# A change to a kernel

A Trainium2 kernel in Tile. Each change is traced through the code before it is run; then its result is given, and at the end why.

## The inputs

From the reference program:

~~~python
D_MODEL = 1024
BATCH = 1
SEQ = 256
DEPTH = 2
RET_HEADS = 4
RET_DK = 256
RET_DV = 512
RET_CHUNK = 128
MLA_HEADS = 8
MLA_NOPE = 128
MLA_ROPE = 64
MLA_V = 128
MLA_Q_RANK = 256
MLA_KV_RANK = 256
ATTN_Q_BLOCK = 128
MOBA_HEADS = 16
MOBA_DH = D_MODEL // MOBA_HEADS
MOBA_BLOCK = 256
MOBA_TOPK = 3
MOBA_Q_CHUNK = 32
ROPE_THETA = 10000.0
LN_EPS = 1e-5
RMS_EPS = 1e-6
NEG = -1e30
DN_ALPHA = (2.0 * DEPTH) ** 0.25
DN_BETA = (8.0 * DEPTH) ** -0.25
N_EVEN = (DEPTH + 1) // 2
N_ODD = DEPTH // 2
RET_W = RET_HEADS * RET_DV
MLA_W = MLA_HEADS * MLA_V
MOBA_W = MOBA_HEADS * MOBA_DH
EVEN_SPLITS = (RET_HEADS * RET_DK, RET_HEADS * RET_DK, RET_W, RET_W,
               MLA_Q_RANK, MLA_KV_RANK, MLA_ROPE, MLA_W)
EVEN_IN = sum(EVEN_SPLITS)
ODD_SPLITS = (MOBA_W, MOBA_W, MOBA_W, MOBA_W)
ODD_IN = sum(ODD_SPLITS)
kernel_name = "hybrid_retention_mla_moba_deepnorm"
_drawn_inputs = setup_inputs
def setup_inputs(seed: int = 0) -> dict:
    key = jax.random.key(seed)
    ks = jax.random.split(key, 16)
    f32 = jnp.float32
    nrm = lambda k, shape, fan_in, gain=1.0: jax.random.normal(k, shape, f32) * (gain * fan_in ** -0.5)
    x = jax.random.normal(ks[0], (BATCH, SEQ, D_MODEL), f32)
    offs = jax.random.randint(ks[1], (BATCH, 1), 0, 1024, dtype=jnp.int32)
    positions = (offs + jnp.arange(SEQ, dtype=jnp.int32)[None, :]).astype(jnp.int32)
    return {
        "x": x,
        "positions": positions,
        "w_in_even": nrm(ks[2], (N_EVEN, D_MODEL, EVEN_IN), D_MODEL),
        "q_norm_even": 1.0 + 0.02 * jax.random.normal(ks[3], (N_EVEN, MLA_Q_RANK), f32),
        "w_uq_even": nrm(ks[4], (N_EVEN, MLA_Q_RANK, MLA_HEADS * (MLA_NOPE + MLA_ROPE)), MLA_Q_RANK),
        "kv_norm_even": 1.0 + 0.02 * jax.random.normal(ks[5], (N_EVEN, MLA_KV_RANK), f32),
        "w_ukv_even": nrm(ks[6], (N_EVEN, MLA_KV_RANK, MLA_HEADS * (MLA_NOPE + MLA_V)), MLA_KV_RANK),
        "w_out_even": nrm(ks[7], (N_EVEN, RET_W + MLA_W, D_MODEL), RET_W + MLA_W, DN_BETA),
        "w_in_odd": nrm(ks[8], (N_ODD, D_MODEL, ODD_IN), D_MODEL),
        "w_out_odd": nrm(ks[9], (N_ODD, MOBA_W, D_MODEL), MOBA_W, DN_BETA),
        "ln_g": 1.0 + 0.02 * jax.random.normal(ks[10], (DEPTH, D_MODEL), f32),
        "ln_b": 0.02 * jax.random.normal(ks[11], (DEPTH, D_MODEL), f32),
    }
def setup_inputs(seed=0):
    import zlib
    import numpy as np
    out = dict(_drawn_inputs(seed))
    spreads = {}
    factors = {'q_norm_even': 8.0, 'w_uq_even': 2.955, 'kv_norm_even': 8.0}
    for name, (base, spread) in spreads.items():
        noise = np.random.default_rng([zlib.crc32(name.encode()), seed]).standard_normal(out[name].shape)
        drawn = base * np.exp(spread * noise) if base else spread * noise
        out[name] = __import__('jax').numpy.asarray(drawn.astype(out[name].dtype))
    for name, factor in factors.items():
        out[name] = (out[name] * factor).astype(out[name].dtype)
    return out
~~~

## The kernel

This version passes the check below. Parts that the changes do not touch are left out, as marked.

~~~python
import math
from contextlib import ExitStack
import numpy as np
import concourse.bass as bass
import concourse.tile as tile
from concourse import mybir
from concourse._compat import with_exitstack
F32 = mybir.dt.float32
F32R = mybir.dt.float32r
BF16 = mybir.dt.bfloat16
I32 = mybir.dt.int32
AF = mybir.ActivationFunctionType
OP = mybir.AluOpType
AX = mybir.AxisListType
P = 128
S = 256
NT = S // P
DM = 1024
KD = DM // P
RH, RDK, RDV = 4, 256, 512
MH, MN, MR, MV = 8, 128, 64, 128
CH, CD = 16, 64
LN_EPS = 1e-5
RMS_EPS = 1e-6
ALPHA = 4.0 ** 0.25
# ... lines 26 to 32 stand in the diff
CPT = 3, 3, 4, 5
MRG = 1, 2, 2, 6
CSC = 3, 3, 3, 3
CAV = 4, 4, 4, 1
MSC = 2, 2, 2, 2
MPT = 5, 4, 3, 3
MAV = 3, 1, 3, 3
# ... lines 40 to 100 stand in the diff
    parts, n = [], 0
    def add(name, a):
        nonlocal n
        CST[name] = (n, n + a.shape[1])
        n += a.shape[1]
        parts.append(np.asarray(a, np.float32))
    i = np.arange(P)
    add("ident", np.eye(P))
    add("mask", np.concatenate([np.zeros((P, P)), np.where(i[None, :] <= i[:, None], 0.0, -1e30)], 1))
    inv_r = np.float32(1.0) / np.power(np.float32(THETA), np.linspace(0.0, 1.0, RDK // 2, dtype=np.float32))
    add("inv_r", inv_r.astype(np.float32)[:, None])
    d = np.arange(0, MR, 2, dtype=np.float32) / np.float32(MR)
    inv = np.float32(1.0) / np.power(np.float32(THETA), d)
    add("inv", np.broadcast_to(inv.astype(np.float32)[None, :], (P, MR // 2)))
    q = np.arange(S)
    for h in range(RH):
        rel = (q[None, :] - i[:, None]).astype(np.float64)
        lg = math.log(1.0 - 2.0 ** (-5.0 - h))
        DEC.append(np.where(rel >= 0, np.exp(lg * np.maximum(rel, 0.0)), 0.0) * RDK ** -0.5)
    for name, width in (("gq", 2), ("gkv", 2), ("posn", NT), ("pos", S)):
        CST[name] = (n, n + width)
        n += width
    return np.ascontiguousarray(np.concatenate(parts, 1)), n
# ... lines 124 to 130 stand in the diff
    even = ctx.enter_context(ExitStack())
# ... lines 132 to 138 stand in the diff
        nc.tensor.matmul(o, ca(a[0]), cb(b[0]), start=start, stop=False, skip_group_check=True)
        nc.tensor.matmul(o, ca(a[1]), cb(b[0]), start=False, stop=False, skip_group_check=True)
        state["mm"] = nc.tensor.matmul(o, ca(a[0]), cb(b[1]), start=False, stop=stop, skip_group_check=True)
    def split_to(hi, lo, src):
        done = nc.scalar.activation(hi, src, AF.Copy)
        nc.vector.tensor_tensor(lo, src, hi.bitcast(F32), op=OP.subtract)
        return done
    def split(src, shape, name, pool=None, tag=None, bufs=1):
        pool = pool or wk
        tag = tag or name
        hi = pool.tile(shape, F32R, name=name + "_h", tag=tag + "_h", bufs=bufs)
# ... lines 150 to 164 stand in the diff
        return ks, [t.rearrange("p (k c) -> p k c", c=len(cols)) for t in wsplit(raw, n, tags)]
    def wsplit(raw, n, tags):
        if not tags:
            return split(raw, [P, n], "w", wp, "w", WBUFS)
        hi, lo = [wk.tile([P, n], F32R, name="w_" + t, tag=t) for t in tags]
# ... lines 170 to 178 stand in the diff
                continue
            try:
                with tc.issue_after(state["mm"].ins):
                    wait = next(entry[1])
            except StopIteration:
                todo.remove(entry)
                continue
            entry[0] = state["tick"] + (wait or 1)
            if wait:
                return
    def until(ready):
        while not ready():
            tick()
# ... lines 192 to 197 left out
    idle = wk.tile([P, 512], BF16, name="idle", tag="sd")
    nc.vector.memset(idle, 0.0)
    pidle = at("pidle")
    for _ in range(WARM):
        nc.tensor.matmul(pidle, idle[:, :P], idle, start=True, stop=True)
    xT_hi = cp.tile([P, KD, S], F32R, name="xT_hi")
    xT_lo = cp.tile([P, KD, S], F32R, name="xT_lo")
# ... lines 205 to 211 stand in the diff
    ident = cc("ident")
    mask = cc("mask")
    gqn, gkvn = cc("gq"), cc("gkv")
    posn_i, pos_i = cc("posn").bitcast(I32), cc("pos").bitcast(I32)
    pm = [[(pp, at)[j](f"pm{t}{j}") for j in range(2)] for t in range(NT)]
    xn = [cp.tile([P, DM], F32, name=f"xn{t}") for t in range(NT)]
    homes = [None] * 4 + [n + e for n in ("rqk", "mqk", "rv") for e in ("_h", "_l")]
    first = [fetch("m", 0 if i == 1 else S, homes[i]) for i in range(KD + 1)]
    for i, (raw, n, ks, cols) in enumerate(first):
# ... lines 221 to 230 stand in the diff
            for t in range(NT):
                mm3(pm[t][j][:, :288], x_rows(k), wv, lambda z: z[:, t * P:(t + 1) * P],
                    lambda z: z[:, i2 * 288:(i2 + 1) * 288], start=k == 0, stop=k == KD - 1)
    H2 = MR // 2
# ... lines 235 to 240 left out
    ang = wk.tile([P, 2 * S], F32, name="ang", tag="rot_a")[:, :na]
    rounds = wk.tile([P, 2 * S], F32, name="rounds", tag="rot_b")[:, :na]
    nc.vector.tensor_copy(posn, posn_i)
    for t in range(NT):
        nc.vector.tensor_scalar(ang[:, S + t * H2:S + (t + 1) * H2], cc("inv"), posn[:, t:t + 1], None, op0=OP.mult)
# ... lines 246 to 265 left out
        nc.scalar.activation(cos, za, AF.Sin, bias=halfpi, scale=-1.0)
    def rope(src, t, nt, nh, dst, tag=None):
# ... lines 268 to 271 left out
        nc.vector.tensor_tensor(v(dst, H2), v(src, H2), c4, op=OP.mult)
        s4 = sinn[:, t:t + nt, :, :].rearrange("p t a d -> p t (a d)")[:, :, None, :].to_broadcast([P, nt, nh, MR])
        nc.vector.tensor_tensor(v(b, MR), v(src, MR), s4, op=OP.mult)
        bv, dv = [z.rearrange("p (n a d) -> p n a d", a=2, d=H2) for z in (b, dst)]
        nc.vector.tensor_tensor(dv, dv, bv[:, :, ::-1, :], op=OP.add)
    def transposed(srcs, n, hi, lo):
        for d in range(0, n, 2):
            pt = at("pt")
            pv = pt.rearrange("p (k s) -> p k s", k=2)
            for t in range(NT):
                for k in range(2):
                    nc.tensor.transpose(pv[:, k, t * P:(t + 1) * P], srcs[t][:, (d + k) * P:(d + k + 1) * P], ident)
# ... lines 284 to 289 stand in the diff
            for t in range(NT):
                junk = wk.tile([P, 256], F32, name="junk", tag="og")
                nc.scalar.activation(junk, pm[t][j][:, :256], AF.Square, accum_out=r[:, t:t + 1])
            nc.vector.tensor_scalar(r, r, 1.0 / 256, RMS_EPS, op0=OP.mult, op1=OP.add)
            rs = wk.tile([P, NT], F32, name=f"rrms{j}")
            nc.gpsimd.tensor_tensor(rs, r, mhalf, op=OP.pow)
            nt = wk.tile([P, NT, 256], F32, name="latn", tag="rT_h", bufs=2)
            latn = [nt[:, t, :] for t in range(NT)]
            for t in range(NT):
                nc.scalar.activation(latn[t], pm[t][j][:, :256], AF.Copy, scale=rs[:, t:t + 1])
            lat.append((latn, g))
        mks = []
        for t in range(NT):
            mk = wk.tile([P, MR], F32, name="mk", tag="mk", bufs=2)
# ... lines 304 to 308 left out
        for j in range(2):
# ... lines 310 to 315 left out
            hi, lo = [z[:, 2 * j:2 * j + 2, :] for z in both]
            for k in range(2):
                nc.scalar.activation(hi[:, k, :], pv[:, k, :], AF.Copy, scale=g[:, k:k + 1])
                nc.vector.scalar_tensor_tensor(lo[:, k, :], pv[:, k, :], g[:, k:k + 1],
                                               hi[:, k, :].bitcast(F32), op0=OP.mult, op1=OP.subtract)
            lat[j] = (hi, lo)
        kds = []
        for t in range(NT):
            kd = wk.tile([P, 2, MR], F32, name="kd", tag="kd", bufs=2)
            rope(mks[t], t, 1, 1, kd[:, 0, :])
            nc.vector.tensor_copy(kd[:, 1, :], kd[:, 0, :])
            kds.append(kd)
        yield LAT2
        pk = at("pk")
        for t in range(NT):
# ... lines 331 to 341 stand in the diff
                done += 1
            tick()
    def blockT_proj(name, o):
        ov = o.rearrange("p (c s) -> p c s", c=2)
        for _ in range(2):
            ks, wv = load(name)
            for i, k in enumerate(ks):
                for c in range(2):
                    mm3(ov[:, c, :], wv, x_rows(k), lambda z: z[:, i, c * P:(c + 1) * P], lambda z: z,
                        start=k == 0 and c == 0, stop=k == KD - 1)
            tick()
    def gate(src, shape, name, bufs):
        s = wk.tile(shape, F32, name=name, tag=name, bufs=bufs)
        nc.scalar.activation(s, src, AF.Tanh, scale=0.5)
        nc.vector.scalar_tensor_tensor(s, s, 1.0, src, op0=OP.add, op1=OP.mult)
        return s
    def rstd_of(stats, eps, half):
        mv = wk.tile([P, 2], F32, name="mv", tag="mv", bufs=4)
        nc.vector.bn_aggr(mv, stats)
        r = wk.tile([P, 2], F32, name="rstd", tag="rstd", bufs=4)
        sc = 4.0 if half else 1.0
        nc.vector.tensor_scalar(r[:, 1:2], mv[:, 1:2], eps, sc, op0=OP.add, op1=OP.mult)
        nc.gpsimd.tensor_tensor(r[:, 0:1], r[:, 1:2], mhalf[:, :1], op=OP.pow)
# ... lines 365 to 371 stand in the diff
            ks, wv = load("qk")
            for i, k in enumerate(ks):
                for c in range(4):
                    mm3(v4[c // 2][:, c % 2, :], wv, x_rows(k), lambda z: z[:, i, c * P:(c + 1) * P],
# ... lines 376 to 381 stand in the diff
            b = wk.tile([P, 2, S], F32, name="rot_b", tag="rot_b")
            nc.vector.tensor_tensor(a, p, cosr[:, None, :].to_broadcast([P, 2, S]), op=OP.mult)
            nc.vector.tensor_tensor(b, p, sinr, op=OP.mult)
            nc.vector.tensor_tensor(a, a, b[:, ::-1, :], op=OP.add)
# ... lines 386 to 435 stand in the diff
        vl = wk.tile([P, NT, RDV], F32R, name="rv_l", tag="rv_l")
# ... lines 437 to 447 stand in the diff
        nm = wk.tile([P, 2, nh], F32, name=tag + "_m", tag=tag + "_m", bufs=3)
        sm = wk.tile([P, 2, nh], F32, name=tag + "_s", tag=tag + "_s", bufs=3)
# ... lines 450 to 456 stand in the diff
                nc.scalar.activation(prob[:, j, a:b], neg[:, :b - a], AF.Exp, bias=nm[:, i, j:j + 1], scale=-1.0,
                                     accum_out=sm[:, i, j:j + 1])
        rinv = wk.tile([P, 2, nh], F32, name=tag + "_i", tag=tag + "_i", bufs=3)
        nc.vector.tensor_scalar(sm, sm, 2.0, None, op0=OP.mult)
        nc.vector.reciprocal(rinv, sm)
        for j in range(nh):
            for i, (a, b) in enumerate(parts):
                nc.scalar.activation(prob[:, j, a:b], prob[:, j, a:b], AF.Copy, scale=rinv[:, i, j:j + 1])
        return prob
    def causal_scores(o, q, k):
        for t, a, n in ((0, 0, P), (1, P, S)):
            mm3(o[:, a:a + n], q, k, lambda y: y[:, t * P:(t + 1) * P], lambda y: y[:, :n], start=t == 0)
    def paired_scores(o, q, k, start):
        for t, c, n in ((0, 0, P), (1, P, S)):
            for i, (x, y) in enumerate(((0, 0), (1, 0), (0, 1))):
# ... lines 472 to 483 left out
    def rotary_queries():
        _, wv = load("uqr")
        pr = [pp("pr") for t in range(NT)]
        for t in range(NT):
            for k in range(2):
                mm3(pr[t], lat[0], wv, lambda z: z[:, k, t * P:(t + 1) * P], lambda z: z[:, k, :],
                    start=k == 0, stop=k == 1)
        qr = []
        for t in range(NT):
            z = wk.tile([P, MH * MR], F32, name="qr", tag="ro", bufs=2)
            rope(pr[t], t, 1, MH, z, "rot_b")
            qr.append(z)
        hi, lo = [wk.tile([P, MH // 2, S], F32R, name="qpe_" + e) for e in "hl"]
        lat.append((hi, lo))
        def later():
            while 3 not in catT:
                yield 0
            transposed(qr, MH // 2, hi, lo)
            got_qpe.append(1)
            yield 1
# ... lines 504 to 509 stand in the diff
        sg = gate(pg, [P, 512], "mgate", 1)
        both = [wk.tile([P, 4, S], F32R, name="mqk_" + e, tag="mqk_" + e) for e in "hl"]
        def nope(wv, l, n):
            pn = pp("pn")
            pv = pn.rearrange("p (a s) -> p a s", a=2)
            for k in range(2):
                for a in range(2):
                    mm3(pv[:, a, :], wv, l, lambda z: z[:, k, a * P:(a + 1) * P], lambda z: z[:, k, :],
                        start=k == 0 and a == 0, stop=k == 1)
            hi, lo = [z[:, 2 * n:2 * n + 2, :] for z in both]
            split_to(hi, lo, pv)
            return hi, lo
        _, uq = load("uq")
        qn = nope(uq, qlat, 0)
        tick()
        _, ukv = load("ukv")
# ... lines 526 to 533 left out
        def attend():
            while not got_qpe:
                yield 0
            sc = [at("sc") for a in range(2)]
            for a in range(2):
                causal_scores(sc[a], [z[:, a, :] for z in qn], [z[:, a, :] for z in kn])
            paired_scores(sc, [z[:, p, :] for z in qpe], kpe, False)
            prob = softmax(sc, (MN + MR) ** -0.5, "msm", 1)
            yield MPT[p]
            pTs = [prob_T(prob, a, "pT", 2) for a in range(2)]
            yield MAV[p]
            po = at("pom")
            pov = po.rearrange("p (a s) -> p a s", a=2)
            for a in range(2):
                av(pov[:, a, :], pTs[a], v, slice(a * P, (a + 1) * P), start=a == 0)
            og = wk.tile([P, 2, S], F32, name="mog", tag="og")
            nc.vector.tensor_tensor(og, pov, sg.rearrange("p (a s) -> p a s", a=2), op=OP.mult)
# ... lines 551 to 556 stand in the diff
        acc = [[(a, b, (pp if a % 512 == 0 else at)("acc")) for a, b in pieces[t]] for t in range(NT)]
        def part(n, wv, t, cols=None):
            for a, b, o in [cols] if cols else acc[t]:
                mm3(o[:, :b - a], src[ks[n]], wv, lambda z: z[:, t * P:(t + 1) * P],
                    lambda z: z[:, 0, a:b], start=n == 0, stop=n == len(ks) - 1)
        n0 = len(ks) - last
        early = [load(name)[1] for _ in range(3)]
        for t in range(NT):
            for n in range(3):
                until(lambda: ks[n] in src)
                part(n, early[n], t)
                tick()
        for n in range(3, n0):
            _, wv = load(name)
# ... lines 571 to 574 left out
        held = [load(name, spare[i] if i < len(spare) else None)[1] for i in range(last)]
        ahead = [(n, load(n)) for n in nxt]
        for cols in acc[0]:
# ... lines 578 to 583 left out
        for cols in acc[1]:
# ... lines 585 to 589 left out
    def layer_norm(y, acc, alpha, g, b, square, after):
# ... lines 591 to 610 left out
        else:
            st = wk.tile([P, n, 6], F32, name="lst", tag="lst", bufs=2)
# ... lines 613 to 618 left out
        for sl in parts[:2]:
            nc.vector.scalar_tensor_tensor(y[:, sl], y[:, sl], mv[:, 0:1], g[:, sl], op0=OP.subtract, op1=OP.mult)
        for j, sl in enumerate(parts):
            if j > 1:
                nc.vector.scalar_tensor_tensor(y[:, sl], y[:, sl], mv[:, 0:1], g[:, sl], op0=OP.subtract, op1=OP.mult)
            state["normed"] = nc.vector.scalar_tensor_tensor(y[:, sl], y[:, sl], r[:, 0:1], b[:, sl],
                                                             op0=OP.mult, op1=OP.add)
            if after:
                after(j, sl)
    def affine_rows(layer, tags):
        pair = []
        for src, tag in zip((lng, lnb), tags):
            tl = wk.tile([P, DM], F32, name=f"{tag}_ln{layer}", tag=tag)
            nc.scalar.dma_start(tl, bass.AP(tensor=src.tensor, offset=src.offset + layer * DM, ap=[[0, P], [1, DM]]))
# ... lines 633 to 656 stand in the diff
            pt = at("pt")
            pv = pt.rearrange("p (k s) -> p k s", k=4)
            for i in range(4):
                nc.tensor.transpose(pv[:, i, :], xn[t][:, (d + i) * P:(d + i + 1) * P], ident)
            sl = (slice(None), slice(d, d + 4), slice(t * P, (t + 1) * P))
            state["turned"] = split_to(xT_hi[sl], xT_lo[sl], pv)
# ... lines 663 to 669 stand in the diff
    oT = {}
    cost = wk.tile([P, S], F32, name="cost")
    sint = wk.tile([P, 2, S], F32, name="sint")
    four = wk.tile([P, 2, NT, 4, H2], F32, name="four")
    for e, z in enumerate((cosn, sinn[:, :, 0, :])):
        nc.vector.tensor_copy(four[:, e], z[:, :, None, :].to_broadcast([P, NT, 4, H2]))
    def tables():
        pt = at("pt")
# ... lines 678 to 681 left out
        nc.scalar.activation(cost, pt[:, :S], AF.Copy)
# ... lines 683 to 693 left out
    def attend_odd(q, qT, kT, v, got):
        st = {}
        def first():
# ... lines 697 to 703 left out
        def third():
            for d in range(2):
                po = at("poc")
# ... lines 707 to 724 left out
    for i in range(2):
        vs.append([pp("pvo") for t in range(NT)])
    def value_chunk(i, wv, ks, t):
        for j, k in enumerate(ks):
            mm3(vs[i][t], x_rows(k), wv, lambda z: z[:, t * P:(t + 1) * P], lambda z: z[:, j, :],
                start=k == 0, stop=k == KD - 1)
    for t in range(NT):
        for n, (_, (ks, wv)) in enumerate(held):
            if turns and n == len(held) - 1:
                turns.pop(0)()
                turns.pop(0)()
            value_chunk(n // 4, wv, ks, t)
    tables()
    values = []
# ... lines 739 to 747 stand in the diff
    for i in range(2):
        hi, lo = [wk.tile([P, NT, 512], F32R, name=f"cv{i}_{e}") for e in "hl"]
        for t in range(NT):
            split_to(hi[:, t, :], lo[:, t, :], vs[i][t])
# ... lines 752 to 758 stand in the diff
        nc.vector.tensor_tensor(a, pv, cost[:, None, :].to_broadcast([P, 2, S]), op=OP.mult)
        nc.vector.tensor_tensor(b, pv, sint, op=OP.mult)
        nc.vector.tensor_tensor(a, a, b[:, ::-1, :], op=OP.add)
        return split(a, [P, 2, S], f"c{n}", bufs=2)
    for q in range(4):
        got = {}
# ... lines 765 to 771 stand in the diff
            (nc.sync, nc.scalar, nc.sync)[j].dma_start(out[t * P:(t + 1) * P, cols], xn[t][:, cols])
        if t == 0:
            state.pop("normed")
# ... lines 775 to 787 stand in the diff
def kernel(x, positions, w_in_even, q_norm_even, w_uq_even, kv_norm_even, w_ukv_even,
           w_out_even, w_in_odd, w_out_odd, ln_g, ln_b):
    import concourse.bacc as bacc
    from concourse.bass_utils import run_bass_kernel_spmd
    A = np.asarray
    mats = {"in0": A(w_in_even)[0], "uq": A(w_uq_even)[0], "ukv": A(w_ukv_even)[0], "out0": A(w_out_even)[0],
            "in1": A(w_in_odd)[0], "out1": A(w_out_odd)[0]}
    xs = A(x)[0]
    pos = np.ascontiguousarray(A(positions)[0], np.int32).view(np.float32)
    arrays = {
# ... lines 798 to 815 stand in the diff
~~~

## The check

Each version is built for the chip and then run in the instruction-level simulator with its race detector on. The run must end, and the outputs must be finite and agree with the reference within bounds. A version can fail by a data race, a semaphore race, a deadlock, NaN or inf, wrong values, a read of memory that it has not written, or a refusal by the build. The simulator fills memory that was never written with NaN and refuses most reads of bytes that still belong to an earlier tile. Tile gives a tile its slot at its first write; tiles of one tag take their slots in the order in which the code first writes them, while other ready work may be reordered; a deadlock over slots is found when the kernel is built.

## Change 1, to the kernel above

~~~diff
--- before.py
+++ after.py
@@ -26,7 +26,8 @@
 THETA = 10000.0
 MAGIC = 12582912.0
 PI_HI = 3.1415925
-WBUFS = 6
+WBUFS = 5
+RAWN = 3
 TAIL = 5
 HOLD = 5
 SCO = 6, 4, 5, 8
@@ -40,61 +41,62 @@
 VAL = 1, 2, 1, 1
 LAT1, LAT2, QR = 5, 1, 7
 WARM = 9
+RATE = 11
+RAWS = tuple(f"r{i}" for i in range(RAWN + 4))
+WRAWS = RAWS[RAWN:]
 OFF = np.cumsum([0, 1024, 1024, 2048, 2048, 256, 256, 64, 1024])
 O_RQ, O_RK, O_RV, O_RG, O_MQ, O_MKV, O_MKR, O_MG = [int(v) for v in OFF[:8]]
 def _r(a, n):
     return list(range(a, a + n))
 def _plan():
-    units = []
+    units = {}
+    def chunk(name, mat, ks, cols):
+        units.setdefault(name, []).append((mat, ks, cols))
     def block(name, mat, cols, ks=_r(0, KD)):
         n = DM // len(cols)
         for i in range(0, len(ks), n):
-            units.append((name, mat, ks[i:i + n], cols))
+            chunk(name, mat, ks[i:i + n], cols)
     mcols = _r(O_MQ, 256) + _r(O_MKR, 32), _r(O_MKV, 256) + _r(O_MKR + 32, 32)
     for k in range(KD):
         for cols in mcols if k == 0 else (mcols[0] + mcols[1],):
-            units.append(("m", "in0", [k], cols))
-    assert len(units) == KD + 1
+            chunk("m", "in0", [k], cols)
     order = []
     for r in range(RH):
-        order += _r(4 * r, 4) + _r(16 + 2 * r, 2) if r < RH - 1 else _r(16 + 2 * r, 2) + _r(4 * r, 4)
-    def even_head(h, mid=None):
+        order += _r(4 * r, 4) + _r(16 + 2 * r, 2) if r % 2 == 0 else _r(16 + 2 * r, 2) + _r(4 * r, 4)
+    for h in range(RH):
         ev = [h * RDK + 2 * i for i in range(RDK // 2)]
         od = [c + 1 for c in ev]
         block("qk", "in0", [O_RQ + c for c in ev + od] + [O_RK + c for c in ev + od])
-        if mid:
-            mid(h)
-        block("v", "in0", _r(O_RV + h * RDV, RDV))
-        block("g", "in0", _r(O_RG + h * RDV, RDV))
-    def even_pair(h):
+        if h == 0:
+            block("v", "in0", _r(O_RV + h * RDV, RDV))
+            block("g", "in0", _r(O_RG + h * RDV, RDV))
+        else:
+            for j in range(2):
+                for ks in (_r(0, 4), _r(4, 4)):
+                    for o in (O_RV, O_RG):
+                        chunk("w", "in0", ks, _r(o + h * RDV + 256 * j, 256))
         block("mg", "in0", _r(O_MG + 256 * h, 256))
         w = MN + MR
         a, b = 2 * h * w, (2 * h + 1) * w
-        units.append(("uq", "uq", [0, 1], _r(a, MN) + _r(b, MN)))
+        chunk("uq", "uq", [0, 1], _r(a, MN) + _r(b, MN))
         w = MN + MV
         a, b = 2 * h * w, (2 * h + 1) * w
-        units.append(("ukv", "ukv", [0, 1], _r(a, MN) + _r(b, MN) + _r(a + MN, MV) + _r(b + MN, MV)))
-    even_head(0)
-    units.append(("uqr", "uq", [0, 1], sum((_r(h * (MN + MR) + MN, MR) for h in range(MH)), [])))
-    for h in range(RH):
-        if h:
-            even_head(h, even_pair if h == RH - 1 else None)
-        if h == 2:
-            for j in range(2):
-                block("oa", "out0", _r(512 * j, 512), order[:12])
-        if h < RH - 1:
-            even_pair(h)
+        chunk("ukv", "ukv", [0, 1], _r(a, MN) + _r(b, MN) + _r(a + MN, MV) + _r(b + MN, MV))
+    chunk("uqr", "uq", [0, 1], sum((_r(h * (MN + MR) + MN, MR) for h in range(MH)), []))
+    for j in range(2):
+        block("oa", "out0", _r(512 * j, 512), order[:12])
     block("ob", "out0", _r(0, DM), order[12:])
     for i in range(2):
-        block("v", "in1", _r(2 * DM + 512 * i, 512))
+        block("cv", "in1", _r(2 * DM + 512 * i, 512))
     for i in range(4):
         for j, n in enumerate("qk"):
             c = j * DM + 256 * i
-            block(n, "in1", sum((_r(c + CD * a + 32 * e, 32) for e in range(2) for a in range(4)), []))
-        block("g", "in1", _r(3 * DM + 256 * i, 256))
+            block("c" + n, "in1", sum((_r(c + CD * a + 32 * e, 32) for e in range(2) for a in range(4)), []))
+        block("cg", "in1", _r(3 * DM + 256 * i, 256))
     block("o1", "out1", _r(0, DM))
     return units, order
-PLAN, OUT_ORDER = _plan()
+CHUNKS, OUT_ORDER = _plan()
+WORDS = P * (KD * S + sum(len(ks) * len(cols) for u in CHUNKS.values() for _, ks, cols in u))
 CST = {}
 DEC = []
 def _consts():
@@ -124,7 +126,7 @@
 CONSTS, NCST = _consts()
 DECAY = np.ascontiguousarray(np.stack(DEC, 1), np.float32)
 @with_exitstack
-def trunk(ctx, tc, x, lng, lnb, w, cst, dec, out):
+def trunk(ctx, tc, stream, x, xt, lng, lnb, w, cst, dec, out):
     nc = tc.nc
     cp = ctx.enter_context(tc.tile_pool(name="const", bufs=1))
     wp = ctx.enter_context(tc.tile_pool(name="weights", bufs=1))
@@ -132,7 +134,9 @@
     wk = even.enter_context(tc.tile_pool(name="even", bufs=1))
     ps = ctx.enter_context(tc.tile_pool(name="psum", bufs=1, space=bass.MemoryType.PSUM))
     def pp(name):
-        return ps.tile([P, 512], F32, name=name, tag="pp", bufs=4)
+        tags = state["pp"]
+        state["ppn"] += 1
+        return ps.tile([P, 512], F32, name=name, tag=tags[state["ppn"] % len(tags)])
     def at(name):
         return ps.tile([P, 512], F32, name=name, tag="at", bufs=4)
     def mm3(o, a, b, ca, cb, start=False, stop=False):
@@ -150,15 +154,22 @@
         lo = pool.tile(shape, F32R, name=name + "_l", tag=tag + "_l", bufs=bufs)
         split_to(hi, lo, src)
         return hi, lo
-    state = {"u": 0, "off": 0, "tick": 0}
-    def fetch(name, extra=0, home=None):
-        tag, _, ks, cols = PLAN[state["u"]]
-        assert tag == name, (tag, name)
+    state = {"off": 0, "tick": 0, "pp": ("p0", "p1", "p2", "p3"), "ppn": -1, "raw": RAWS, "rawn": -1}
+    left = {n: list(u) for n, u in CHUNKS.items()}
+    at_off = {}
+    def fetch(name, extra=0, home=None, unit=None):
+        mat, ks, cols = unit or left[name].pop(0)
         n = len(ks) * len(cols) + extra
-        raw = wk.tile([P, n], F32, name="raw", tag=home) if home else wp.tile([P, n], F32, name="raw", tag="raw", bufs=4)
-        nc.sync.dma_start(raw, bass.AP(tensor=w.tensor, offset=w.offset + state["off"], ap=[[n, P], [1, n]]))
-        state["u"] += 1
-        state["off"] += n * P
+        if not home:
+            state["rawn"] += 1
+            home = state["raw"][state["rawn"] % len(state["raw"])]
+        raw = wk.tile([P, n], F32, name="raw", tag=home)
+        key = mat, tuple(ks), tuple(cols)
+        if key not in at_off:
+            at_off[key] = state["off"]
+            stream.append((mat, ks, cols, extra))
+            state["off"] += n * P
+        nc.sync.dma_start(raw, bass.AP(tensor=w.tensor, offset=w.offset + at_off[key], ap=[[n, P], [1, n]]))
         return raw, n, ks, cols
     def load(name, tags=None, raw=None):
         raw, n, ks, cols = raw or fetch(name)
@@ -170,9 +181,21 @@
         split_to(hi, lo, raw)
         return hi, lo
     todo = []
+    wino_steps = []
     def add(task, wait=1):
         todo.append([state["tick"] + wait, task])
     def tick():
+        slot()
+        state["due"] = state.get("due", 0) + RATE
+        while state["due"] >= 10:
+            state["due"] -= 10
+            if wino_steps:
+                done = next(wino_steps[0], None)
+                if done is None:
+                    wino_steps.pop(0)
+                elif done:
+                    slot()
+    def slot():
         state["tick"] += 1
         for entry in list(todo):
             if entry[0] > state["tick"]:
@@ -205,7 +228,6 @@
     def x_rows(k):
         return xT_hi[:, k, :], xT_lo[:, k, :]
     cs = cp.tile([P, NCST], F32, name="cs")
-    decay = wk.tile([P, RH, S], F32, name="decay", tag="decay")
     def cc(name):
         a, b = CST[name]
         return cs[:, a:b]
@@ -221,10 +243,9 @@
         k = ks[0]
         if i != 1:
             at_act = split_to(xT_hi[:, k, :], xT_lo[:, k, :], raw[:, :S])
-            for at_k, dst, src in ((2, cs, cst), (4, decay, dec)):
-                if k == at_k:
-                    with tc.issue_after(at_act.ins):
-                        nc.scalar.dma_start(dst, src)
+            if k == 2:
+                with tc.issue_after(at_act.ins):
+                    nc.scalar.dma_start(cs, cst)
         wv = wsplit(raw[:, n - len(cols):], len(cols), None)
         for i2 in range(len(cols) // 288):
             j = max(i2, int(i == 1))
@@ -284,6 +305,7 @@
             split_to(hi[:, d:d + 2, :], lo[:, d:d + 2, :], pv)
     lat = []
     got_qpe = []
+    attended = []
     def latents():
         for j, g in ((0, gqn), (1, gkvn)):
             r = wk.tile([P, NT], F32, name=f"rms{j}")
@@ -331,11 +353,13 @@
             nc.tensor.transpose(pk[:, t * P:(t + 1) * P], kds[t].rearrange("p a d -> p (a d)"), ident)
         lat.append(split(pk[:, :S], [P, S], "kpe"))
         yield 1
-    def block_proj(name, lhs, tiles, nk=KD):
+    def block_proj(name, lhs, tiles, nk=KD, ready=None):
         done = 0
         while done < nk:
             ks, wv = load(name)
             for i, k in enumerate(ks):
+                if ready:
+                    until(lambda: ready(done))
                 for t in range(NT):
                     mm3(tiles[t], lhs(k), wv, lambda z: z[:, t * P:(t + 1) * P], lambda z: z[:, i, :],
                         start=done == 0, stop=done == nk - 1)
@@ -365,7 +389,9 @@
         nc.vector.scalar_tensor_tensor(r[:, 1:2], mv[:, 0:1], -1.0, r[:, 0:1], op0=OP.mult, op1=OP.mult)
         return r
     catT = {}
-    def retention(h, mid=None):
+    def retention(h, got, prev):
+        decay = wk.tile([P, S], F32, name="decay", tag="decay")
+        nc.scalar.dma_start(decay, dec[:, h, :])
         pq, pkk = pp("pq"), pp("pkk")
         v4 = [z.rearrange("p (c s) -> p c s", c=2) for z in (pq, pkk)]
         for _ in range(KD // 2):
@@ -376,6 +402,7 @@
                         lambda z: z, start=k == 0 and c % 2 == 0, stop=k == KD - 1)
             tick()
         qkT = []
+        until(lambda: "scored" in prev)
         both = [wk.tile([P, 4, S], F32R, name="rqk_" + e, tag="rqk_" + e) for e in "hl"]
         for n, p in enumerate(v4):
             a = wk.tile([P, 2, S], F32, name="rot_a", tag="rot_a")
@@ -386,50 +413,52 @@
             qkT.append([z[:, 2 * n:2 * n + 2, :] for z in both])
             split_to(*qkT[n], a)
         qT, kT = qkT
-        got = {}
         def scores():
+            while "o" not in prev:
+                yield 0
+            got["scored"] = True
             pst = at("pst")
             for c in range(2):
                 mm3(pst[:, :S], kT, qT, lambda z: z[:, c, :P], lambda z: z[:, c, :], start=c == 0, stop=c == 1)
             for c in range(2):
                 mm3(pst[:, S:S + P], kT, qT, lambda z: z[:, c, P:], lambda z: z[:, c, P:], stop=c == 1)
             sd = wk.tile([P, S + P], F32, name="sd", tag="sd")
-            nc.vector.tensor_tensor(sd[:, :S], pst[:, :S], decay[:, h, :], op=OP.mult)
-            nc.vector.tensor_tensor(sd[:, S:], pst[:, S:S + P], decay[:, h, :P], op=OP.mult)
+            nc.vector.tensor_tensor(sd[:, :S], pst[:, :S], decay, op=OP.mult)
+            nc.vector.tensor_tensor(sd[:, S:], pst[:, S:S + P], decay[:, :P], op=OP.mult)
             got["sT"] = split(sd, [P, S + P], "sT")
             yield 1
-        def values():
-            while "v" not in got or "sT" not in got:
-                yield 0
-            sT, v = got["sT"], got["v"]
-            po = [at("po") for t in range(NT)]
-            mm3(po[0], sT, v[0], lambda z: z[:, :P], lambda z: z, start=True, stop=True)
-            mm3(po[1], sT, v[0], lambda z: z[:, P:S], lambda z: z, start=True)
-            mm3(po[1], sT, v[1], lambda z: z[:, S:], lambda z: z, stop=True)
-            got["o"] = []
-            for t in range(NT):
-                st = wk.tile([P, 6], F32, name="st", tag="st", bufs=2)
-                nc.vector.bn_stats(st, po[t])
-                r = rstd_of(st, LN_EPS, True)
-                o = wk.tile([P, RDV], F32, name="ro", tag="ro", bufs=2)
-                state["late"] = nc.scalar.activation(o, po[t], AF.Identity, scale=r[:, 0:1], bias=r[:, 1:2])
-                got["o"].append(o)
-            yield 1
-        def merge():
-            while "o" not in got:
-                yield 0
-            for t in range(NT):
-                nc.vector.tensor_tensor(got["o"][t], got["o"][t], got["g"][t], op=OP.mult)
-            yield MRG[h]
-            hi = wk.tile([P, 4, S], F32R, name=f"rT{h}_h", tag="rT_h", bufs=2)
-            lo = wk.tile([P, 4, S], F32R, name=f"rT{h}_l", tag="rT_l", bufs=2)
-            transposed(got["o"], 4, hi, lo)
-            for i in range(4):
-                catT[4 * h + i] = (hi[:, i, :], lo[:, i, :])
-            yield 1
         add(scores(), SCO[h])
-        if mid:
-            mid(h)
+    def values(h, got, prev):
+        while "v" not in got or "sT" not in got or "merged" not in prev:
+            yield 0
+        sT, v = got["sT"], got["v"]
+        po = [at("po") for t in range(NT)]
+        mm3(po[0], sT, v[0], lambda z: z[:, :P], lambda z: z, start=True, stop=True)
+        mm3(po[1], sT, v[0], lambda z: z[:, P:S], lambda z: z, start=True)
+        mm3(po[1], sT, v[1], lambda z: z[:, S:], lambda z: z, stop=True)
+        got["o"] = []
+        for t in range(NT):
+            st = wk.tile([P, 6], F32, name="st", tag="st", bufs=2)
+            nc.vector.bn_stats(st, po[t])
+            r = rstd_of(st, LN_EPS, True)
+            o = wk.tile([P, RDV], F32, name="ro", tag="ro", bufs=2)
+            nc.scalar.activation(o, po[t], AF.Identity, scale=r[:, 0:1], bias=r[:, 1:2])
+            got["o"].append(o)
+        yield 1
+    def merge(h, got):
+        while "o" not in got or h > 1 and "room" not in state:
+            yield 0
+        for t in range(NT):
+            nc.vector.tensor_tensor(got["o"][t], got["o"][t], got["g"][t], op=OP.mult)
+        yield MRG[h]
+        hi = wk.tile([P, 4, S], F32R, name=f"rT{h}_h", tag="rT_h", bufs=2)
+        lo = wk.tile([P, 4, S], F32R, name=f"rT{h}_l", tag="rT_l", bufs=2)
+        transposed(got["o"], 4, hi, lo)
+        for i in range(4):
+            catT[4 * h + i] = (hi[:, i, :], lo[:, i, :])
+        got["merged"] = True
+        yield 1
+    def values_gate(h, got, prev):
         pvv = [pp("pv") for t in range(NT)]
         block_proj("v", x_rows, pvv)
         vh = wk.tile([P, NT, RDV], F32R, name="rv_h", tag="rv_h")
@@ -437,11 +466,105 @@
         for t in range(NT):
             split_to(vh[:, t, :], vl[:, t, :], pvv[t])
         got["v"] = [(vh[:, t, :], vl[:, t, :]) for t in range(NT)]
-        add(values(), VAL[h])
+        add(values(h, got, prev), VAL[h])
         pg = [pp("pg") for t in range(NT)]
         block_proj("g", x_rows, pg)
         got["g"] = [gate(pg[t], [P, RDV], "rgate", 2) for t in range(NT)]
-        add(merge())
+        add(merge(h, got))
+    def x_sums():
+        halves = []
+        for j in range(2):
+            r = wk.tile([P, 4, S], F32, name="xraw", tag="mqk_" + "hl"[j])
+            nc.sync.dma_start(r, xt[:, 4 * j:4 * j + 4, :])
+            halves.append(r)
+        a = [[halves[j][:, :, t * P:(t + 1) * P] for j in range(2)] for t in range(NT)]
+        tmp = [wk.tile([P, 2, 4, P], F32, name="xsum", tag="rT_l", bufs=2) for _ in range(2)]
+        s1, s3, mz, ms4 = [tmp[i // 2][:, i % 2] for i in range(4)]
+        nc.vector.tensor_tensor(s1, a[1][0], a[1][1], op=OP.subtract)
+        nc.vector.tensor_tensor(s3, a[0][0], a[1][0], op=OP.subtract)
+        nc.vector.tensor_tensor(mz, s1, a[0][0], op=OP.subtract)
+        nc.vector.tensor_tensor(ms4, mz, a[0][1], op=OP.add)
+        out = []
+        for i, z in enumerate(tmp):
+            hi, lo = [wk.tile([P, 2, 4, P], F32R, name=f"xs{i}_{e}", tag=f"xs{i}_{e}") for e in "hl"]
+            split_to(hi, lo, z)
+            out += [(hi[:, n], lo[:, n]) for n in range(2)]
+        return out
+    def wino(h, got, prev):
+        s1, s3, mz, ms4 = sums
+        xa = [[[z[:, 4 * j:4 * j + 4, t * P:(t + 1) * P] for z in (xT_hi, xT_lo)] for j in range(2)] for t in range(NT)]
+        while "o" not in prev:
+            yield 0
+        vh = wk.tile([P, NT, RDV], F32R, name="rv_h", tag="rv_h")
+        vl = wk.tile([P, NT, RDV], F32R, name="rv_l", tag="rv_l")
+        while "merged" not in prev:
+            yield 0
+        state["pp"], state["raw"] = ("p0", "p1"), RAWS[:RAWN]
+        g = [wk.tile([P, RDV], F32, name="rgate", tag="rgate", bufs=2) for t in range(NT)]
+        def product(o, xs, b, first, last):
+            hi, lo = [z.rearrange("p (k c) -> p k c", c=256) for z in wsplit(b, DM, None)]
+            for k in range(4):
+                mm3(o, xs, (hi, lo), lambda z: z[:, k, :], lambda z: z[:, k, :],
+                    start=first and k == 0, stop=last and k == 3)
+        def plus(dst, src):
+            nc.vector.tensor_tensor(dst, dst, src, op=OP.add)
+        for j in range(2):
+            sl = slice(256 * j, 256 * j + 256)
+            units = left["w"][:4]
+            del left["w"][:4]
+            raws = [None] * 5
+            def get(i):
+                state["wrn"] = state.get("wrn", -1) + 1
+                raws[i] = fetch("w", home=WRAWS[state["wrn"] % len(WRAWS)], unit=units[min(i, 3)])[0]
+            pa = ps.tile([P, 512], F32, name="pwa", tag="p2")
+            pe = ps.tile([P, 512], F32, name="pwe", tag="p3")
+            oa, of, oe = pa[:, :256], pa[:, 256:], pe[:, :256]
+            get(0)
+            product(oa, xa[0][0], raws[0], True, False)
+            yield 1
+            get(2)
+            product(of, xa[0][1], raws[2], False, True)
+            get(1)
+            get(3)
+            plus(raws[0], raws[1])
+            vt = wk.tile([P, 256], F32, name="vt", tag="vt")
+            c11 = wk.tile([P, 256], F32, name="c11", tag="c11")
+            nc.scalar.activation(c11, of, AF.Copy)
+            nc.vector.tensor_tensor(vt, oa, c11, op=OP.add)
+            split_to(vh[:, 0, sl], vl[:, 0, sl], vt)
+            plus(raws[1], raws[3])
+            plus(raws[3], raws[0])
+            yield 1
+            product(oa, mz, raws[3], False, False)
+            u2 = wk.tile([P, 256], F32, name="u2", tag="u2")
+            nc.scalar.activation(u2, oa, AF.Copy)
+            plus(raws[2], raws[3])
+            yield 1
+            product(oe, s1, raws[0], True, False)
+            ec = wk.tile([P, 256], F32, name="ec", tag="c11")
+            nc.scalar.activation(ec, oe, AF.Copy)
+            yield 1
+            product(oa, s3, raws[1], False, False)
+            nc.vector.tensor_tensor(g[1][:, sl], ec, oa, op=OP.subtract)
+            yield 1
+            product(oa, xa[1][1], raws[2], False, True)
+            split_to(vh[:, 1, sl], vl[:, 1, sl], oa)
+            if j:
+                got["v"] = [(vh[:, t, :], vl[:, t, :]) for t in range(NT)]
+                add(values(h, got, prev), VAL[h])
+            yield 1
+            get(4)
+            product(oe, ms4, raws[4], False, True)
+            nc.vector.tensor_tensor(g[0][:, sl], oe, u2, op=OP.subtract)
+            if not j:
+                yield 1
+        for t in range(NT):
+            z = wk.tile([P, RDV], F32, name="gt", tag="rot_a")
+            nc.scalar.activation(z, g[t], AF.Tanh, scale=0.5)
+            nc.vector.scalar_tensor_tensor(g[t], z, 1.0, g[t], op0=OP.add, op1=OP.mult)
+        got["g"] = g
+        add(merge(h, got))
+        yield 1
     def softmax(sc, scale, tag, pb):
         nh = len(sc)
         prob = wk.tile([P, nh, 3 * P], F32, name="prob", tag="prob", bufs=pb)
@@ -450,7 +573,7 @@
         parts = ((0, P), (P, P + S))
         for j in range(nh):
             for i, (a, b) in enumerate(parts):
-                neg = wk.tile([P, S], F32, name="neg", tag="neg", bufs=4)
+                neg = wk.tile([P, S], F32, name="neg", tag="neg", bufs=2)
                 nc.vector.tensor_tensor_reduce(out=neg[:, :b - a], in0=sc[j][:, a:b], in1=mask[:, S - b + a:],
                                                scale=-scale, scalar=3e38, op0=OP.add, op1=OP.min,
                                                accum_out=nm[:, i, j:j + 1])
@@ -504,6 +627,7 @@
         add(later(), QR)
         tick()
     def mla(p):
+        until(lambda: p == 0 or p - 1 in attended)
         qlat, kvlat, kpe, qpe = lat
         pg = pp("pmg")
         blockT_proj("mg", pg)
@@ -551,6 +675,7 @@
             hi, lo = split(og, [P, 2, S], f"mT{p}", tag="mT", bufs=2)
             for i in range(2):
                 catT[16 + 2 * p + i] = (hi[:, i, :], lo[:, i, :])
+            attended.append(p)
             yield 1
         add(attend(), MSC[p])
     def out_proj(name, ks, src, last, between, pieces, spare=(), nxt=""):
@@ -633,24 +758,33 @@
             pair.append(tl)
         return pair
     add(latents())
-    for h in range(RH):
-        retention(h, mla if h == RH - 1 else None)
-        if h == 2:
-            with tc.issue_after(state["late"].ins):
-                for t in range(NT):
-                    nc.scalar.dma_start(xn[t], x[t * P:(t + 1) * P, :])
-            for j in range(2):
-                sl = slice(j * 512, (j + 1) * 512)
-                pa = [pp("pa") for t in range(NT)]
-                block_proj("oa", lambda k: catT[k], pa, 12)
-                for t in range(NT):
-                    nc.vector.scalar_tensor_tensor(xn[t][:, sl], xn[t][:, sl], ALPHA, pa[t],
-                                                   op0=OP.mult, op1=OP.add)
-        if h == 0:
-            rotary_queries()
-        if h < RH - 1:
-            mla(h)
-    rows = affine_rows(0, ("decay", "rv_h"))
+    heads = [{} for _ in range(RH)]
+    none = dict.fromkeys(("o", "merged", "scored"), True)
+    retention(0, heads[0], none)
+    sums = x_sums()
+    values_gate(0, heads[0], none)
+    rotary_queries()
+    wino_steps += [wino(h, heads[h], heads[h - 1]) for h in range(1, RH)]
+    mla(0)
+    retention(1, heads[1], heads[0])
+    mla(1)
+    retention(2, heads[2], heads[1])
+    for t in range(NT):
+        nc.scalar.dma_start(xn[t], x[t * P:(t + 1) * P, :])
+    for j in range(2):
+        sl = slice(j * 512, (j + 1) * 512)
+        pa = [pp("pa") for t in range(NT)]
+        block_proj("oa", lambda k: catT[k], pa, 12, lambda i: OUT_ORDER[i] in catT)
+        for t in range(NT):
+            nc.vector.scalar_tensor_tensor(xn[t][:, sl], xn[t][:, sl], ALPHA, pa[t], op0=OP.mult, op1=OP.add)
+    state["room"] = True
+    mla(2)
+    retention(3, heads[3], heads[2])
+    mla(3)
+    while wino_steps:
+        tick()
+    state["pp"], state["raw"] = ("p0", "p1", "p2", "p3"), RAWS
+    rows = affine_rows(0, ("rv_l", "rv_h"))
     def after_even(t, acc):
         def turn(j):
             d = 4 * j
@@ -663,7 +797,7 @@
         layer_norm(xn[t], acc, 1.0, *rows, False, None)
         return [lambda: turn(0), lambda: turn(1)]
     held, turns = out_proj("ob", OUT_ORDER[12:], catT, TAIL, after_even, [((0, 512), (512, 1024))] * 2,
-             [[n + e for e in ("_h", "_l")] for n in ("rqk", "mqk", "lat", "qpe")], "v" * HOLD)
+             [[n + e for e in ("_h", "_l")] for n in ("rqk", "mqk", "lat", "qpe")], ["cv"] * HOLD)
     even.close()
     wk = ctx.enter_context(tc.tile_pool(name="odd", bufs=1))
     rows = affine_rows(1, ("lng", "lnb"))
@@ -739,9 +873,9 @@
     for n in range(len(held), 8):
         if "turned" in state:
             with tc.issue_after(state.pop("turned").ins):
-                ks, wv = load("v")
+                ks, wv = load("cv")
         else:
-            ks, wv = load("v")
+            ks, wv = load("cv")
         for t in range(NT):
             value_chunk(n // 4, wv, ks, t)
         tick()
@@ -752,7 +886,7 @@
         values.append((hi, lo))
     def rotated(n):
         pj = pp("pj")
-        blockT_proj(n, pj)
+        blockT_proj("c" + n, pj)
         pv = pj.rearrange("p (c s) -> p c s", c=2)
         a = wk.tile([P, 2, S], F32, name="rot_a", tag="rot_a")
         b = wk.tile([P, 2, S], F32, name="rot_b", tag="rot_b")
@@ -765,7 +899,7 @@
         qT, kT = rotated("q"), rotated("k")
         add(attend_odd(q, qT, kT, values[q // 2], got), CSC[q])
         pg = pp("pg")
-        blockT_proj("g", pg)
+        blockT_proj("cg", pg)
         got["g"] = gate(pg, [P, 512], "cgate", 2)
     def after_odd(t, acc):
         def store(j, cols):
@@ -775,13 +909,13 @@
         layer_norm(xn[t], acc, ALPHA, *rows, t == 0, store)
     out_proj("o1", _r(0, 8), oT, TAIL, after_odd,
              (((0, 512), (512, 1024)), ((0, 512), (512, 768), (768, 1024))))
-    assert state["u"] == len(PLAN)
-def _pack(mats, xt):
+    assert state["off"] == WORDS and not any(left.values())
+def _pack(mats, xt, stream):
     out = []
-    for u, (name, m, ks, cols) in enumerate(PLAN):
+    for m, ks, cols, extra in stream:
         a = mats[m].reshape(-1, P, mats[m].shape[1])
         a = a[ks][:, :, cols].transpose(1, 0, 2).reshape(P, -1)
-        if name == "m" and u != 1:
+        if extra:
             a = np.concatenate([xt[ks[0]], a], 1)
         out.append(a.reshape(-1))
     return np.concatenate(out)
@@ -798,18 +932,20 @@
         "x": np.ascontiguousarray(xs),
         "lng": np.ascontiguousarray(A(ln_g)),
         "lnb": np.ascontiguousarray(A(ln_b)),
-        "w": _pack(mats, xs.T.reshape(KD, P, S)),
+        "xt": np.ascontiguousarray(xs.T.reshape(KD, P, S).transpose(1, 0, 2)),
         "cst": np.concatenate([CONSTS, A(q_norm_even)[0].reshape(2, P).T, A(kv_norm_even)[0].reshape(2, P).T,
                                pos.reshape(NT, P).T, np.broadcast_to(pos, (P, S))], 1),
         "dec": DECAY,
     }
-    nc = bacc.Bacc("TRN2", target_bir_lowering=False, num_devices=1)
-    args = {}
+    nc = bacc.Bacc("TRN2", target_bir_lowering=False, num_devices=1, dynamic_dma_scratch_size=1024)
+    args = {"w": nc.dram_tensor("w", (WORDS,), F32, kind="ExternalInput").ap()}
+    stream = []
     for n, a in arrays.items():
         args[n] = nc.dram_tensor(n, a.shape, mybir.dt.from_np(a.dtype), kind="ExternalInput").ap()
     args["out"] = nc.dram_tensor("out", (S, DM), F32, kind="ExternalOutput").ap()
     with tile.TileContext(nc, schedule_with_timeline_sim=True) as tc:
         with tc.manual_schedule(engines={mybir.EngineType.PE}):
-            trunk(tc, **args)
+            trunk(tc, stream, **args)
+    arrays["w"] = _pack(mats, xs.T.reshape(KD, P, S), stream)
     r = run_bass_kernel_spmd(nc, [arrays], core_ids=[0])
     return r.results[0]["out"].reshape(1, S, DM)
~~~

### Trace

1. Hunks, in order.
- Constants: `WBUFS` 6 to 5; `RAWS` r0..r6, `WRAWS` r3..r6, `RATE = 11`.
- `_plan`: a dictionary of chunks; v/g of heads 1..3 become "w" chunks; `order` and `WORDS` change.
- `trunk` takes `stream` and `xt`; `pp` becomes a ring of single-slot PSUM tags p0..p3.
- `fetch`: raws move to `wk` tags; offsets are keyed.
- `tick`: calls `slot()` and then advances `wino_steps`.
- `decay`: now per head.
- `block_proj`: gains `ready`. `retention` is split into `values`, `merge` and `values_gate`.
- New: `x_sums`, `wino`. `neg` bufs 4 to 2; `attended` added.
- Main sequence, names of odd chunks, `_pack`, `xt` and a DMA scratch of 1024.

2. Does the stream add up? A repeated key reuses its offset, so `get(4)` fetches unit 3 again without advancing `off`. The chunk keys are distinct, and eight "m" fetches carry S extra columns, which `KD * S` counts. `_pack` walks `stream` in offset order and tests `extra`. This agrees with `state["off"] == WORDS`.

3. Is the seven-product algebra right? Units are B11 (K0,V), B12 (K0,G), B21, B22. s1=a10-a11, s3=a00-a10, mz=s1-a00, ms4=mz+a01. After the `plus` calls r0=B11+B12, r1=B12+B22, r3=B11+B12+B22, r2=r3+B21.
- V0 = a00·B11 + a01·B21.
- G1 = s1·r0 - (a00·B11 + mz·r3 + s3·r1): B11 cancels, B12 gets a10, B22 gets -mz-s3=a11.
- V1 adds a11·r2: B11 gets a10, B12 and B22 get 0, B21 gets a11.
- G0 = s1·r0 + ms4·B22 - u2: B12 gets a00, B22 gets a01.
All four outputs are right.

4. Are the PSUM flags right? `oa` starts with `True`, which clears the bits of the whole bank (the Trainium skill, PSUM page). `of` follows with `False` on clear bits and overwrites. Later `oa` products find their bits set and add. `oe` has its own bank. Each vector operation there has one PSUM input, because `c11`, `ec` and `u2` are SBUF copies. Operands are legal.

5. Do the wino raws collide? Gets go r3, r4, r5, r6, then `get(4)` on r3, whose `raws[0]` was last split in the s1 product. For j=1 they go r4, r5, r6, r3, each past its last use. The ring is ordered with the code.

6. Does `WBUFS = 5` starve the tail? The fifth `held` load and five `ahead` loads want six slots. The sixth waits for the matmuls on the held one, which come earlier in PE order than the value matmuls and need nothing from `ahead`. That costs time, not progress.

7. Can a single-slot PSUM tag be live when `wino` takes it? `wino` writes `tag="p2"` and `tag="p3"`, and restricts `state["pp"]` only for later calls. A tile given p2 before that point keeps it. The `pp` calls from `ppn = -1` are:
- pm00, pm10: 0, 1 on p0, p1.
- retention(0) `pq`, `pkk`: 2, 3 on p2, p3.
- `pvv`: 4, 5 on p0, p1. `pg`: 6, 7 on p2, p3.
- `pr`: 8, 9 on p0, p1.
- mla(0) `pg = pp("pmg")`: 10, so 10 % 4 = 2, which is p2.
Printed transposes use `at`. Some lines of `latents` and the table setup are left out and could in principle hold a `pp` call.

8. When does wino(1) first run? The ticks are counted by hand.
- retention(0) has four ticks: 1..4. `until` does not tick, since `none` holds "scored". `scores` is added with SCO[0]=6, due 10.
- The v projection: ticks 5..8. `values` is added, due 9.
- The g projection: ticks 9..12. At 9 `values` yields 0. At 10 `scores` sets `sT` and yields 1, which ends that slot. At 11 `scores` ends and `values` sets "o". At 12 `values` ends.
- `merge` is added, due 13. `rotary_queries` has one tick, 13: `merge` multiplies and yields MRG[0]=1, due 14.
- `wino_steps` is filled next. `latents` yields 5, 1, 1 as far as the printed constants show and is gone by then; a one-slot delay of `scores` would leave ticks 13 and 14 the same.

9. mla(0) then runs: `until(lambda: p == 0 ...)` passes and `pmg` is made. The first trip of `blockT_proj` loads k=0..3 and writes `pmg`, which takes p2. Then comes tick 14. `slot()` runs the second part of `merge(0)`, which sets `got["merged"] = True`. In the same tick `due` is 3 + 11 = 14, so one step of `wino_steps[0]` runs. Both guards, `"o" not in prev` and `"merged" not in prev`, are now false. The step goes on to `pa = ps.tile(..., tag="p2")` and `product(oa, xa[0][0], raws[0], True, False)`.

10. Who releases p2? `pmg` still needs k=4..7 from the second trip of `blockT_proj`, then `gate(pg, ...)`. Those matmuls are written after wino's product. The PE is under `tc.manual_schedule(engines={mybir.EngineType.PE})`, so its instructions keep the code's order. The wino matmul waits for p2, p2 waits for the gate, and the gate waits for matmuls behind that wino matmul. In the old code `pp` had `bufs=4` in one tag and nothing interleaved claimed a fixed bank. Only an unseen extra `pp` call or an extra delay of `merge` would open this cycle.

11. Other tags across yields: `rgate` waits for "merged", `rv_h` for "o", `rqk` for "scored", and rT of head 2 for "room", set after the oa matmuls. These close. `block_proj` with `ready` keeps one w pair live during ticks, and four others remain for wino. The full space sum cannot be formed from the printed lines.

12. Weighing: algebra, flags, stream and raw ring hold. The fault met first is the slot cycle on PSUM tag p2 between `pmg` and `pwa` at tick 14, independent of timing because both orders are fixed by the trace. The forecast is a deadlock reported while the kernel is built. The remaining doubt is the omitted lines that could shift the ring or the ticks.

Verdict before the run: it deadlocks (chance of passing: 24 in 100).

### Result

The version deadlocked.

~~~text
DeadlockException: Deadlock detected!
Tile raw_1205 (needed by I-1206, InstDMACopy from kernel.py::172) is waiting for a slot of tag 'r4' of pool 'even' (bufs=1); all of that tag's slots are held by raw_861.
Tile raw_1269 (needed by I-1270, InstDMACopy from kernel.py::172) is waiting for a slot of tag 'r5' of pool 'even' (bufs=1); all of that tag's slots are held by raw_879.
Tile raw_1154 (needed by I-1155, InstDMACopy from kernel.py::172) is waiting for a slot of tag 'r2' of pool 'even' (bufs=1); all of that tag's slots are held by raw_951.
Tile raw_1184 (needed by I-1185, InstDMACopy from kernel.py::172) is waiting for a slot of tag 'r3' of pool 'even' (bufs=1); all of that tag's slots are held by raw_813.
Tile decay_1610 (needed by I-1611, InstDMACopy from kernel.py::394) is waiting for a slot of tag 'decay' (without tag= or offset=, a tile's tag is its name) of pool 'even' (bufs=1); all of that tag's slots are held by decay_1007.
Tile raw_1239 (needed by I-1240, InstDMACopy from kernel.py::172) is waiting for a slot of tag 'r0' of pool 'even' (bufs=1); all of that tag's slots are held by raw_1011.
Tile pwa_811 (needed by I-819, InstMatmult from kernel.py::143) is waiting for a slot of tag 'p2' of pool 'psum' (bufs=1); all of that tag's slots are held by pmg_760.
Tile w_h_953 (needed by I-955, InstActivation from kernel.py::147) is waiting for a slot of tag 'w_h' (without tag= or offset=, a tile's tag is its name) of pool 'weights' (bufs=5); all of that tag's slots are held by w_h_815, w_h_833, w_h_863, w_h_899, w_h_918.
Tile raw_1355 (needed by I-1356, InstDMACopy from kernel.py::172) is waiting for a slot of tag 'r1' of pool 'even' (bufs=1); all of that tag's slots are held by raw_1106.
Tile raw_1792 (needed by I-1793, InstDMACopy from kernel.py::172) is waiting for a slot of tag 'r6' of pool 'even' (bufs=1); all of that tag's slots are held by raw_1287.
[cut]
~~~

## Trying a fix

Step 10 found this cycle: `pwa_811` waits for `p2` of pool `psum`, held by `pmg_760`; the raw and `w_h_953` waits back up behind it. The message is cut. A repair can withdraw `p2` and `p3` from `pp` before `wino` can tick, including for `retention(1)`.

~~~diff
--- before.py
+++ after.py
@@ -765,6 +765,7 @@
     values_gate(0, heads[0], none)
     rotary_queries()
+    mla(0)
+    state["pp"] = ("p0", "p1")
     wino_steps += [wino(h, heads[h], heads[h - 1]) for h in range(1, RH)]
-    mla(0)
     retention(1, heads[1], heads[0])
     mla(1)
~~~

`pmg` finishes before `wino` starts, and `pq` and `pkk` then take only `p0` and `p1`. Narrowing the ring before `mla(0)` would have put `pmg` behind `pr`, whose `qr` waits for tag `ro` and thus for the later transposes of `merge(0)`. No space is added. The later start only moves ticks, which the guards absorb. Left-out lines of `mla` and the values of the new algebra, never yet run, are the remaining risk. Chance of passing: 77 in 100.

The patched version passed the check.

The run confirms the cause: with `mla(0)` ahead of `wino_steps` and the ring narrowed after it the build ends and the values agree; the patched version was not run on a chip. The patch cures the fault. It gives up the overlap of `mla(0)` with `wino(1)` and keeps the rest of the change. Neither the moved call nor the added line was tested alone, so the run does not show that a repair must have the added line: the tags that `pq` and `pkk` would take without it rest on left-out lines of `mla`. The rival, narrowing the ring before `mla(0)`, was not run. The `state["pp"]` half of the assignment in `wino` is now redundant.

## Why change 1 failed

When the PE keeps written order, PE work written from a `tick()` may not claim the slot of a single-slot tag while the release of the tile in it still needs PE instructions written later: the release then lies behind the claim. The rule comes from the code and the message. Before the change, `pp` had four slots under one tag, and no `tick()` inside a projection wrote a tile on a fixed tag of that ring.

On a chip. The build stops while the instructions are being ordered, so no program exists and nothing reaches a chip.

The trace in hindsight. Steps 7 to 10 decided it and hold: ring index 10, tick 14, and PE order behind the wino product. The recount agrees: 4 + 4 + 4 + 1 ticks before `mla(0)`, `due` 3 + 11 = 14. Steps 7 and 8 leaned on left-out lines for extra `pp` calls and the yields of `latents`; the message settles that `pmg` held p2. The pass of the patched version settles the doubts of steps 6 and 11 about `WBUFS = 5` and space, for the build and simulator, and bears out the algebra and flags of steps 3 and 4.

To carry over. When a background generator stepped from `tick()` takes a fixed single-slot PSUM tag, list every tile the foreground holds across that tick, compute its tag, and see whether its release needs matmuls written later on the ordered PE. Restricting the shared ring inside the generator's first step covers only later `pp` calls; the matmuls that the release of a tile already on the tag needs must stand before the claim in the PE's order.
